# A change to a kernel

A Trainium2 kernel in raw Bass. Each change is traced through the code before it is run; then its result is given, and at the end why.

## The inputs

From the reference program:

~~~python
D_MODEL = 2048
BATCH = 1
SEQ = 256
DEPTH = 2
N_META = 16
N_A = DEPTH // 2
N_B = DEPTH - N_A
HG_KDIM = 128
HG_HEADS = D_MODEL // HG_KDIM
HG_FDIM = HG_HEADS * HG_KDIM
HG_VDIM = D_MODEL // HG_HEADS
CHUNK = 64
FOX_HEADS = 16
FOX_HDIM = D_MODEL // FOX_HEADS
Q_BLOCK = 128
EPS = 1e-6
MASK_VALUE = -1e30
DEPTH_2 = 1
HYENA_WIDTH = 1024
HYENA_ORDER = 2
HYENA_EMB = 33
HYENA_FILTER_HIDDEN = 64
HYENA_FAST_DECAY = 0.3
HYENA_SLOW_DECAY = 1.5
HYENA_TARGET = 1e-2
MLSTM_WIDTH = 1024
MLSTM_HEADS = 4
MLSTM_HEAD_DIM = MLSTM_WIDTH // MLSTM_HEADS
MLSTM_CHUNK = 128
N_MLSTM_GATES = 4 * MLSTM_HEADS
SHORT_CONV = 3
SHORT_CONV_CH = 3 * HYENA_WIDTH + 2 * MLSTM_WIDTH
IN_COLS = SHORT_CONV_CH + 2 * MLSTM_WIDTH + N_MLSTM_GATES + 2 * D_MODEL
FFN_HIDDEN = -(-8 * D_MODEL // (3 * 256)) * 256
RMS_EPS = 1e-6
_drawn_inputs = setup_inputs
def setup_inputs(seed=0):
    out = dict(first_inputs(seed))
    for name, value in second_inputs(seed + 1).items():
        if name != "x":
            out[name + "_2"] = value
    return out
def setup_inputs(seed=0):
    import zlib
    import numpy as np
    out = dict(_drawn_inputs(seed))
    spreads = {}
    factors = {'gamma_lb': 6.844,
     'a_norm': 3.129,
     'a_out_norm': 4.174,
     'kv_norm': 8.0,
     'fox_b_f': 4.451,
     'fox_k_norm': 8.0,
     'b_norm': 8.0,
     'b_q_norm': 8.0,
     'filt_freq1_2': 30.072,
     'filt_freq2_2': 30.968,
     'norm1_w_2': 8.0,
     'w_in_2': 3.483,
     'conv_w_2': 3.466,
     'conv_b_2': 64.0,
     'filt_w1_2': 3.624,
     'filt_b1_2': 4.386,
     'filt_w2_2': 3.616,
     'filt_b2_2': 8.0,
     'filt_w3_2': 3.584,
     'hyena_bias_2': 5.976,
     'mlstm_gate_bias_2': 64.0,
     'w_branch_a_2': 3.52,
     'w_branch_b_2': 64.0,
     'w_out_2': 3.473,
     'norm2_w_2': 64.0,
     'w_gate_up_2': 33.992,
     'w_down_2': 34.008}
    for name, (base, spread) in spreads.items():
        noise = np.random.default_rng([zlib.crc32(name.encode()), seed]).standard_normal(out[name].shape)
        drawn = base * np.exp(spread * noise) if base else spread * noise
        out[name] = jnp.asarray(drawn.astype(out[name].dtype))
    for name, factor in factors.items():
        out[name] = (out[name] * factor).astype(out[name].dtype)
    return out
~~~

## The kernel

This version passes the check below. Parts that the changes do not touch are left out, as marked.

~~~python
from contextlib import ExitStack
import numpy as np
import concourse.bass as bass
from concourse import mybir
F32 = mybir.dt.float32
F32R = mybir.dt.float32r
U32 = mybir.dt.uint32
ALU = mybir.AluOpType
ACT = mybir.ActivationFunctionType
X = mybir.AxisListType.X
P = 128
D = 2048
NT = D // P
META, SEQ = 16, 256
T = META + SEQ
HEADS = 16
HW = 1024
HT = HW // P
MH = 4
# ... lines 20 to 30 left out
for _name, _w in (("a_norm", NT), ("a_out_norm", NT), ("kv_norm", NT), ("k_norm", NT), ("b_norm", NT),
# ... lines 32 to 42 left out
class Product:
# ... lines 44 to 52 left out
    def first(self, gg, c):
        return self.c0 + gg * self.k_chunks + c
    def slot(self, gg, c):
        return self.first(gg, c) % RING
    def index(self, p, gg, c):
        return p * (2 * self.k_chunks) + self.first(gg, c)
    def landings(self, p, gg, c):
        return p * (2 * self.k_chunks // RING) + (self.first(gg, c) // RING + 1)
# ... lines 61 to 96 left out
        before = self.prologue + sum(a + b for a, b in self.fills[:i])
# ... lines 98 to 104 left out
def layout():
# ... lines 106 to 112 left out
    p["b_in"] = Columns(2 * HEADS, META, SEQ)
# ... lines 114 to 122 left out
def program(nc, stream, h_in, params, consts, masks_a, mask_fox, mask_ml, dft, windows, z_pos, w1, w2, w3, out):
# ... lines 124 to 126 left out
    pieces = {"a_in": 4, "a_out": 4, "kv": 4, "b_in": 4, "b_out": 4, "w2": 4, "branches": 4, "out2": 4,
              "gate_up": 4}
    piece0, x_split = {}, {}
    total = 0
    for name, n in pieces.items():
        piece0[name], total = total, total + n
        x_split[name] = total
    with ExitStack() as ctx:
        sems = {}
        def S(name):
            if name not in sems:
                sems[name] = ctx.enter_context(nc.semaphore(name))
            return sems[name]
        def sb(stack, name, shape, dt=F32):
            return stack.enter_context(nc.sbuf_tensor(name, shape, dt))
        raw = [sb(ctx, f"raw{i}", [P, CHUNK]) for i in range(RING)]
        hi = [sb(ctx, f"hi{i}", [P, CHUNK], F32R) for i in range(RING)]
        lo = [sb(ctx, f"lo{i}", [P, CHUNK], F32R) for i in range(RING)]
        H = sb(ctx, "H", [P, NT, T])
        par = sb(ctx, "par", [P, NPARAM])
        cst = sb(ctx, "cst", [P, 288])
        small = sb(ctx, "small", [P, 2, T])
        eps_t = sb(ctx, "eps_t", [P, 1])
        ident_r = sb(ctx, "ident_r", [P, HEADS], F32R)
        h2T = sb(ctx, "h2T", [FILT, SEQ])
        ident = cst[:, 0:128]
        ones = cst[:, 128:256]
# ... lines 154 to 159 stand in the diff
            return cst[0:rows, i:i + 1].to_broadcast([rows, P])
        with ExitStack() as ph:
            m_VT = sb(ph, "m_VT", [P, 2, HW])
            m_NM = [sb(ph, f"m_NM{s}", [P, 2, SEQ]) for s in range(2)]
            m_W = [sb(ph, f"m_W{s}", [P, 2, SEQ]) for s in range(2)]
            m_P = [sb(ph, f"m_P{s}", [P, 2, SEQ]) for s in range(2)]
            MR = sb(ph, "MR", [MH, 2, 6, SEQ])
        with ExitStack() as ph:
            y_win = sb(ph, "y_win", [P, 2, 2, 512])
            y_FB = sb(ph, "y_FB", [P, 2, 2, 512])
            y_SUM = sb(ph, "y_SUM", [P, 2, 512])
            y_K = sb(ph, "y_K", [P, 2, 2, 512])
            y_U = sb(ph, "y_U", [P, 2, 512])
        with ExitStack() as ph:
# ... lines 174 to 189 left out
            gam = sb(ph, "gam", [P, 7, NT])
            dec = sb(ph, "dec", [P, HEADS, 5])
        with ExitStack() as ph:
            BK = sb(ph, "BK", [P, NT, T])
            BV = sb(ph, "BV", [P, NT, T])
            BQ = sb(ph, "BQ", [P, NT, SEQ])
            BZ = sb(ph, "BZ", [P, NT, SEQ])
            fox_m = sb(ph, "fox_m", [P, 416])
            F_row = sb(ph, "F_row", [HEADS, 6, T])
            F_parts = sb(ph, "F_parts", [P, 2, 416], F32R)
            b_FQ = sb(ph, "b_FQ", [P, 2 * HEADS])
            b_gq = sb(ph, "b_gq", [P, NT])
            b_PT = [sb(ph, f"b_PT{s}", [P, 640]) for s in range(2)]
            b_st = sb(ph, "b_st", [P, 2, 3, 2])
# ... lines 204 to 214 stand in the diff
                with ExitStack() as late:
                    b_VT = [sb(late, f"b_VT{s}", [P, 384]) for s in range(2)]
                    b_L = [sb(late, f"b_L{s}", [P, 416]) for s in range(2)]
        with ExitStack() as ph:
            MG = sb(ph, "MG", [P, 2 * NT, SEQ])
            HY = sb(ph, "HY", [P, 3 * HT, SEQ])
            MO = sb(ph, "MO", [P, HT, SEQ])
            with ExitStack() as sub:
                MV = sb(sub, "MV", [P, HT, SEQ])
                QK = sb(sub, "QK", [P, 2 * HT, SEQ])
                ml_m = sb(sub, "ml_m", [P, 2, 2, SEQ])
                dftm = sb(sub, "dftm", [P, 4, 2, SEQ])
                m_C = sb(sub, "m_C", [P, 16])
            with ExitStack() as sub:
                w3_0 = sb(sub, "w3_0", [FILT, 4, 512])
                y_T = [sb(sub, f"y_T{s}", [P, 2, 512]) for s in range(2)]
                w3_1 = sb(sub, "w3_1", [FILT, 4, 512])
            w3_t = (w3_0, w3_1)
        with ExitStack() as ph:
            with ExitStack() as sub:
                g_scratch = sb(sub, "g_scratch", [P, NT, SEQ])
# ... lines 236 to 244 left out
        for name in ("a_in", "a_out", "kv", "b_in", "b_out", "w2", "out2", "gate_up"):
# ... lines 246 to 248 left out
        prod["b_in"].full_rms = True
# ... lines 250 to 259 left out
        def follow(eng, q, chunk, before, parts, mid=lambda: None, at=2, early={}):
            def group(p, gg, then):
                for c in range(q.k_chunks):
                    if then is before and c in early:
                        early[c]()
# ... lines 265 to 304 left out
        def _(gp):
            gp.dma_start(a_m[:, :, :], masks_a).then_inc(S("masks_a_landed"), 16)
            def fold_squares(i, scratch, n):
                for half in range(2):
                    gp.wait_ge(S("squares"), 4 * i + 2 * half + 2)
                    t = scratch[:, 8 * half:8 * half + 4, 0:n]
                    gp.tensor_tensor(t, t, scratch[:, 8 * half + 4:8 * half + 8, 0:n], ALU.add)\
                        .then_inc(S("squares_adding"), 1)
                gp.wait_ge(S("squares_adding"), 3 * (i - 1) + 2)
                t = scratch[:, 0:4, 0:n]
                gp.tensor_tensor(t, t, scratch[:, 8:12, 0:n], ALU.add).then_inc(S("squares_adding"), 1)
                gp.wait_ge(S("squares_adding"), 3 * (i - 1) + 3)
                t = scratch[:, 0:2, 0:n]
                gp.tensor_tensor(t, t, scratch[:, 2:4, 0:n], ALU.add).then_inc(S("squares_folded"), 1)
            for h in range(HEADS):
                gp.wait_ge(S("a_exp"), 4 * (h + 1))
                w = a_W[h % 2]
                gp.tensor_tensor(w[:, 2, :], AF[:, h, :], w[:, 2, :], ALU.mult).then_inc(S("a_state_in"), 1)
                gp.tensor_tensor(AB[:, h, :], AQ[:, h, :], AB[:, h, :], ALU.mult).then_inc(S("a_state_in"), 1)
            fold_squares(1, AB, T)
            gp.wait_ge(S("xl_ready"), x_split["kv"])
            gp.dma_start(fox_m[:, :], mask_fox).then_inc(S("mask_fox_landed"), 16)
            gp.wait_ge(S("xl_ready"), x_split["b_in"])
# ... lines 328 to 333 stand in the diff
            fold_squares(2, MG, SEQ)
            w3_halves = w3.rearrange("p (b h n) -> h p b n", h=2, n=512)
            gp.wait_ge(S("m_vt"), 4)
            gp.dma_start(w3_0[:, :, :], w3_halves[0]).then_inc(S("w3_landed0"), 16)
            gp.wait_ge(S("m_num"), 2 * MH)
            gp.dma_start(y_win[:, :, :, :], windows[:, :, :, 0:512]).then_inc(S("window_landed0"), 16)
            gp.wait_ge(S("m_out"), MH)
            gp.dma_start(w3_1[:, :, :], w3_halves[1]).then_inc(S("w3_landed1"), 16)
            gp.wait_ge(S("y_windowed"), 4 * 2)
            gp.dma_start(y_win[:, :, :, :], windows[:, :, :, 512:1024]).then_inc(S("window_landed1"), 16)
            fold_squares(3, g_scratch, SEQ)
        @block.scalar
        def _(act):
            n_self = [0]
            def own(ins, name=None, count=None):
                if name is None:
                    n_self[0] += 1
                name, count = name or "act_own", count or n_self[0]
                ins.then_inc(S(name), 1)
                act.wait_ge(S(name), count)
# ... lines 354 to 373 left out
            def squares(q, scratch, tok0, n):
                act.activation(scratch[:, 4 * q:4 * q + 4, 0:n], H[:, 4 * q:4 * q + 4, tok0:tok0 + n],
                               ACT.Square).then_inc(S("squares"), 1)
            def scaled_input(name, i, scratch, tok0, n):
# ... lines 378 to 382 left out
                if i[1] is not None:
                    for q in range(4):
                        act.wait_ge(S("xl_ready"), piece0[name] + q + 1)
                        squares(q, scratch, tok0, n)
            def rms(i, n):
                act.wait_ge(S("sum_ready"), i + 1)
                act.activation(small[:, 0, 0:n], PS[:, sum_bank[i], 0:n], ACT.Sqrt, bias=eps_t[:, :], scale=1.0 / D)\
# ... lines 390 to 408 left out
            def a_first_sums():
# ... lines 410 to 412 left out
                act.activation(gam[:, 3:5, :], gam[:, 1:3, :], ACT.Exp).then_inc(S("gam_exp"), 1)
            def first(do, after):
# ... lines 415 to 420 left out
            def with_log(p, gg):
                quarter = 2 * (p - 4) + gg
                act.wait_ge(S("a_forget"), 4 * quarter + 4)
                act.activation(AB[:, 4 * quarter:4 * quarter + 4, :], AF[:, 4 * quarter:4 * quarter + 4, :],
                               ACT.Ln).then_inc(S("a_log"), 1)
            tail = follow(act, q, chunk, lambda: None,
                          [(2, first(a_first_sums, through(q, AQ, 0, ACT.Silu, "a_act"))),
                           (2, through(q, AF, 2, ACT.Sigmoid, "a_act")), (2, with_log)], early=a_early)
            def a_exps(h):
                w = a_W[h % 2]
                act.wait_ge(S("a_diff"), 4 * (h + 1))
                own(act.activation(w[:, 1, :], w[:, 0, :], ACT.Exp, scale=-1.0), "a_exp", 4 * h + 1)
                act.activation(w[:, 0, :], w[:, 0, :], ACT.Exp).then_inc(S("a_exp"), 1)
                act.activation(w[:, 2, :], w[:, 2, :], ACT.Exp).then_inc(S("a_exp"), 1)
                act.activation(AB[:, h, :], AB[:, h, :], ACT.Exp).then_inc(S("a_exp"), 1)
            def a_out_copy(h):
                act.wait_ge(S("a_o"), h + 1)
                act.activation(AF[:, h, :], PS[:, 7, 0:T], ACT.Square).then_inc(S("a_oe"), 1)
# ... lines 439 to 445 left out
            def a_inverse(g):
                act.wait_ge(S("a_var"), 4 * g + 4)
                v = AF[:, 4 * g:4 * g + 4, :]
                own(act.activation(v, v, ACT.Ln, bias=eps_t[:, :], scale=1.0 / P))
                act.activation(v, v, ACT.Exp, scale=-0.5).then_inc(S("a_inv"), 1)
# ... lines 451 to 460 left out
            own(act.activation(dec[:, :, :], AB[:, :, 15::64], ACT.Exp), "a_decay", 1)
# ... lines 462 to 493 left out
                a_out_copy(HEADS - 1)
                a_silu(3)
                a_split(2)
            def a_end():
                a_variance(HEADS - 1)
                a_inverse(3)
            follow(act, prod["a_out"], chunk, lambda: None, [(2, nothing)],
                   early={3: a_last, 4: a_rest, 5: a_end, 6: lambda: a_split(3)})
            follow(act, prod["kv"], chunk, lambda: scaled_input("kv", (1, 1), AB, 0, T), [(4, nothing)],
                   lambda: rms(1, T))
            mini(prod["fl"])
            def b_mid():
                act.wait_ge(S("f_abs"), 1)
# ... lines 507 to 547 stand in the diff
            def b_split(g):
                act.wait_ge(S("b_y"), 4 * g + 4)
                act.activation(XH[:, 4 * g:4 * g + 4, 0:SEQ], BZ[:, 4 * g:4 * g + 4, :], ACT.Copy)\
                    .then_inc(S("xh_ready"), 1)
            def b_pt_copy(h):
                act.wait_ge(S("b_pt"), h + 1)
                if h >= 2:
                    act.wait_ge(S("b_o"), h - 1)
                act.activation(b_PT[h % 2][:, 0:384], PS[:, 6, 0:384], ACT.Copy).then_inc(S("b_pta"), 1)
# ... lines 557 to 562 stand in the diff
                act.wait_ge(S("b_vt"), i + 1)
                if i >= 2:
                    act.wait_ge(S("b_o"), i - 1)
                act.activation(b_VT[s][:, 0:256], PS[:, 5, 128:384], ACT.Copy).then_inc(S("b_v"), 1)
                act.activation(b_VT[s][0:16, 256:384], PS[0:16, 5, 0:128], ACT.Copy).then_inc(S("b_v"), 1)
                for k in B_PLAN.prepared[i][0]:
                    prep(z0 + k)
                if i >= 1:
                    b_pt_copy(i - 1)
                act.wait_ge(S("b_max"), 2 * (i + 1))
                act.activation(b_L[s][:, 0:144], b_L[s][:, 0:144], ACT.Exp, bias=b_st[:, s, 0, 0:1],
                               accum_out=b_st[:, s, 1, 0:1]).then_inc(S("b_exp"), 1)
                act.activation(b_L[s][:, 144:416], b_L[s][:, 144:416], ACT.Exp, bias=b_st[:, s, 0, 1:2],
                               accum_out=b_st[:, s, 1, 1:2]).then_inc(S("b_exp"), 1)
# ... lines 577 to 587 left out
            follow(act, prod["b_out"], chunk, lambda: None, [(2, nothing)],
                   early={3: b_last, 4: lambda: b_split(2), 6: lambda: b_split(3)})
# ... lines 590 to 598 left out
            def mixers():
                act.wait_ge(S("m_gates_scaled"), 1)
                for d in range(2):
                    for k in range(2):
                        r = 32 * (2 * d + k)
                        act.activation(MR[:, d, k, :], small[r:r + MH, 0, 0:SEQ], ACT.Identity,
                                             bias=pc("gate_b", 0, slice(r, r + MH))).then_inc(S("m_gates"), 1)
                act.wait_ge(S("m_abs"), 1)
                own(act.activation(MR[:, :, 3, :], MR[:, :, 2, :], ACT.Exp, scale=-1.0))
                act.activation(MR[:, :, 3, :], MR[:, :, 3, :], ACT.Ln, bias=ones[0:MH, 0:1]).then_inc(S("m_ln"), 1)
# ... lines 609 to 613 left out
                act.activation(MR[:, :, 1, :], MR[:, :, 3, :], ACT.Exp).then_inc(S("m_floor"), 1)
# ... lines 615 to 617 left out
                for n in range(2 * MH + 1):
                    if n < 2 * MH:
# ... lines 620 to 623 left out
                        for st in range(2):
                            k = 8 * d + 4 * st + h
                            act.activation(m_W[s][:, st, :], m_NM[s][:, st, :], ACT.Exp, bias=m_C[:, k:k + 1])\
# ... lines 627 to 653 left out
            follow(act, prod["br_b"], chunk, mixers, [(2, nothing)], at=3, early={2: tail_w2})
# ... lines 655 to 683 left out
        def _(dve):
            n_self = [0]
            def own(ins, name=None, count=None):
                if name is None:
                    n_self[0] += 1
                name, count = name or "dve_own", count or n_self[0]
                ins.then_inc(S(name), 1)
                dve.wait_ge(S(name), count)
# ... lines 692 to 696 left out
            def chunk(q, p, gg, c):
# ... lines 698 to 700 left out
                dve.tensor_tensor(lo[s][:, :], raw[s][:, :], hi[s][:, :].bitcast(F32), ALU.subtract)\
                    .then_inc(lo_ready, 1)
            def prep(k):
                dve.wait_ge(hi_ready, k + 1)
                dve.wait_ge(chunk_used, k + 1)
                dve.tensor_tensor(lo[k % RING][:, :], raw[k % RING][:, :], hi[k % RING][:, :].bitcast(F32),
                                  ALU.subtract).then_inc(lo_ready, 1)
# ... lines 708 to 720 left out
            def gained(k, gain, scratch, tok0, n):
                for t in range(4 * k, 4 * k + 4):
                    dve.tensor_scalar(scratch[:, t, 0:n], H[:, t, tok0:tok0 + n], pc(gain, t), None, ALU.mult)\
# ... lines 724 to 741 left out
            def lo_piece(name, k, src, n):
                dve.wait_ge(S("xh_ready"), piece0[name] + k + 1)
                dve.tensor_tensor(XL[:, 4 * k:4 * k + 4, 0:n], src, XH[:, 4 * k:4 * k + 4, 0:n].bitcast(F32),
                                  ALU.subtract).then_inc(S("xl_ready"), 1)
            def rms(i, n):
                dve.wait_ge(S("rms_ready"), i + 1)
                own(dve.reciprocal(small[:, 1, 0:n], small[:, 0, 0:n]))
# ... lines 749 to 752 left out
            dve.memset(eps_t[:, :], EPS).then_inc(S("eps_set"), 1)
            dve.wait_ge(S("params_landed"), 16)
            rows = slice(0, FILT)
            def filter_argument(layer):
                dve.wait_ge(S("f_mm"), layer + 1)
                own(dve.tensor_scalar(f_t[:, 0, :], PS[rows, 4, 0:SEQ], pc(f"filt_b{layer + 1}", 0, rows),
                                      pc(f"filt_f{layer + 1}", 0, rows), ALU.add, ALU.mult))
# ... lines 760 to 783 left out
            def a_first_sums():
# ... lines 785 to 787 left out
                dve.tensor_tensor(gam[:, 1, :], g0, gam[:, 0, :], ALU.subtract).then_inc(S("gam_diff"), 1)
                dve.tensor_tensor(gam[:, 2, :], g1, gam[:, 0, :], ALU.subtract).then_inc(S("gam_diff"), 1)
                dve.wait_ge(S("gam_exp"), 1)
                own(dve.tensor_tensor(gam[:, 0, :], gam[:, 3, :], gam[:, 4, :], ALU.add))
                own(dve.reciprocal(gam[:, 0, :], gam[:, 0, :]))
# ... lines 793 to 814 left out
            tail = follow(dve, q, chunk, lambda: None, [(2, with_sums), (2, scaled(q, AF, 2)), (2, forget)], early=a_early)
            def a_diffs(h):
# ... lines 817 to 822 left out
                dve.tensor_tensor(w[:, 0, META:].rearrange("p (c t) -> p c t", c=4), chunks, middle, ALU.subtract)\
                    .then_inc(S("a_diff"), 1)
                dve.tensor_copy(w[:, 0, 0:META], AB[:, h, 0:META]).then_inc(S("a_diff"), 1)
                dve.tensor_tensor(w[:, 2, META:].rearrange("p (c t) -> p c t", c=4), last, chunks, ALU.subtract)\
                    .then_inc(S("a_diff"), 1)
                dve.tensor_tensor(w[:, 2, 0:META], AB[:, h, META - 1:META].to_broadcast([P, META]), AB[:, h, 0:META],
                                  ALU.subtract).then_inc(S("a_diff"), 1)
# ... lines 830 to 874 left out
            def a_finish(g):
                dve.wait_ge(S("a_inv"), g + 1)
                for h in range(4 * g, 4 * g + 4):
                    own_last(dve.scalar_tensor_tensor(out=AQ[:, h, :], in0=AQ[:, h, :], scalar=pc("a_out_norm", h),
# ... lines 879 to 926 left out
            tail = follow(dve, prod["a_out"], chunk, lambda: None, [(2, residual(prod["a_out"], "kv_norm", AB, 0, T))],
                          early={3: a_last, 4: lambda: a_split(2), 5: a_end, 6: lambda: a_split(3)})
# ... lines 929 to 936 left out
            tail_kv = follow(dve, q, chunk, kv_input, [(2, scaled(q, BK, 0)), (2, scaled(q, BV, 2))], kv_mid)
            mini(prod["fl"])
            q = prod["b_in"]
            def b_input():
# ... lines 941 to 944 left out
                scaled_input("b_in", "b_norm", BN, META, SEQ, 0)
                own(dve.tensor_scalar(F_row[:, 0, :], F_row[:, 0, :], pc("b_f", 0, slice(0, HEADS)), None, ALU.add))
                dve.scalar_tensor_tensor(out=F_row[:, 1, :], in0=F_row[:, 0, :], scalar=-1.0, in1=F_row[:, 0, :],
                                         op0=ALU.mult, op1=ALU.max).then_inc(S("f_abs"), 1)
                dve.tensor_scalar(b_gq[:, :], par[:, COLS["q_norm"]:COLS["q_norm"] + NT], float(P) ** -0.5, None, ALU.mult)\
                    .then_inc(S("b_gq"), 1)
            q = prod["b_in"]
            def b_mid():
                dve.wait_ge(S("f_ln"), 1)
                own(dve.scalar_tensor_tensor(out=F_row[:, 4, :], in0=F_row[:, 0, :], scalar=0.0, in1=F_row[:, 3, :],
                                             op0=ALU.min, op1=ALU.subtract))
                own(dve.tensor_tensor_scan(F_row[:, 5, :], ones[0:HEADS, 0:1].to_broadcast([HEADS, T]), F_row[:, 4, :], 0.0,
                                           ALU.mult, ALU.add), "f_sum", 1)
                own(dve.tensor_scalar(F_row[:, 1, :], F_row[:, 5, :], -1.0, None, ALU.mult), "f_sum", 2)
                for a, b in ((0, 144), (144, 416)):
                    own(dve.tensor_copy(F_parts[0:HEADS, 0, a:b], F_row[:, 1, 0:b - a]))
                    dve.tensor_tensor(F_parts[0:HEADS, 1, a:b], F_row[:, 1, 0:b - a], F_parts[0:HEADS, 0, a:b].bitcast(F32),
                                      ALU.subtract).then_inc(S("f_parts"), 1)
                dve.tensor_copy(ident_r[:, :], ident[:, 0:HEADS]).then_inc(S("f_parts"), 1)
            rs_b = small[:, 1, META:T].unsqueeze(1).to_broadcast([P, 2, SEQ])
            def b_pair(dst, m, tile, name):
# ... lines 966 to 985 stand in the diff
                    dve.wait_ge(S("b_o"), h - 1)
                dve.tensor_copy(b_PT[h % 2][0:16, 384:640], PS[0:16, 7, 0:256]).then_inc(S("b_ptb"), 1)
            def b_logits(h):
                s = h % 2
                dve.wait_ge(S("b_s"), h + 1)
                if h == 0:
                    dve.wait_ge(S("mask_fox_landed"), 16)
                if h >= 2:
                    dve.wait_ge(S("b_pt"), h - 1)
                for i, (a, b) in enumerate(((0, 144), (144, 416))):
                    dve.scalar_tensor_tensor(out=b_L[s][:, a:b], in0=PS[:, 4, a:b],
                                             scalar=b_FQ[:, HEADS * i + h:HEADS * i + h + 1],
                                             in1=fox_m[:, a:b], op0=ALU.add, op1=ALU.add).then_inc(S("b_logit"), 1)
                dve.wait_ge(S("b_logit"), 2 * (h + 1))
                for i, (a, b) in enumerate(((0, 144), (144, 416))):
                    dve.tensor_reduce(b_st[:, s, 0, i:i + 1], b_L[s][:, a:b], X, ALU.max, negate=True)\
                        .then_inc(S("b_max"), 1)
            def b_probs(h):
                s = h % 2
                dve.wait_ge(S("b_exp"), 2 * (h + 1))
                own(dve.reciprocal(b_st[:, s, 2, :], b_st[:, s, 1, :]))
                for i, (a, b) in enumerate(((0, 144), (144, 416))):
                    dve.tensor_scalar(b_L[s][:, a:b], b_L[s][:, a:b], b_st[:, s, 2, i:i + 1], None, ALU.mult)\
                        .then_inc(S("b_p"), 1)
            def b_product(h):
                dve.wait_ge(S("b_o"), h + 1)
                dve.wait_ge(S("b_act"), h // 2 + 1)
                dve.tensor_tensor(BZ[:, h, :], PS[:, 7, SEQ:2 * SEQ], BZ[:, h, :], ALU.mult).then_inc(S("b_y"), 1)
            def b_split(g):
# ... lines 1015 to 1022 stand in the diff
                for s in range(2):
                    own_last(dve.memset(b_VT[s][:, 256:384], 0.0))
                own_wait()
                dve.sem_inc(S("b_cleared"), 1)
            prep(q.c0)
            prep(q.c0 + 1)
            b_input()
            prep(q.c0 + 2)
            prep(q.c0 + 3)
            for k in range(2 * HEADS):
                if k % 4 == 0 and k:
                    b_pair(BQ, k // 4 - 1, 0, "b_q")
                if k == 1:
                    b_clear()
                if k == 2:
# ... lines 1038 to 1061 stand in the diff
                    b_pt_copy(i - 1)
                b_logits(i)
                for k in B_PLAN.prepared[i][1]:
                    prep(z0 + k)
                b_probs(i)
                for m in B_PLAN.pairs_at(i):
                    if m < HEADS // 2 - 1:
                        b_pair(BZ, m, HEADS, "b_z")
                if 1 <= i < HEADS - 1:
                    b_product(i - 1)
            def b_last():
                b_pair(BZ, HEADS // 2 - 1, HEADS, "b_z")
                b_split(0)
                b_pt_copy(HEADS - 1)
# ... lines 1076 to 1080 left out
            tail_b = follow(dve, prod["b_out"], chunk, lambda: None,
                            [(2, residual(prod["b_out"], "norm1", MG, META, SEQ))],
                            early={3: b_last, 4: b_rest, 6: lambda: b_split(3)})
# ... lines 1084 to 1121 left out
            def mlstm():
# ... lines 1123 to 1130 left out
                own(dve.scalar_tensor_tensor(out=MR[:, :, 1, :], in0=MR[:, :, 1, :], scalar=0.0, in1=MR[:, :, 3, :],
                                             op0=ALU.min, op1=ALU.subtract))
                one = ones[0:MH, 0:1].to_broadcast([MH, SEQ])
# ... lines 1134 to 1137 left out
                own(dve.tensor_tensor(MR[:, :, 0, :], MR[:, :, 0, :], MR[:, :, 2, :], ALU.subtract), "m_cr", 1)
# ... lines 1139 to 1141 left out
                own(dve.tensor_tensor(MR[:, :, 3, :], MR[:, :, 5, :], MR[:, :, 2, :], ALU.subtract))
# ... lines 1143 to 1168 left out
                dve.reciprocal(MR[:, :, 2, :], MR[:, :, 0, :]).then_inc(S("m_rden"), 1)
# ... lines 1170 to 1182 left out
            def hyena():
                def windowed(u):
# ... lines 1185 to 1195 left out
                    dve.tensor_tensor(y_FB[:, 0, :, :], y_FB[:, 0, :, :], y_FB[:, 1, :, :], ALU.subtract)\
                        .then_inc(S("y_sums"), 1)
                def spectra_product(u):
# ... lines 1199 to 1203 left out
                    for part in range(n_parts):
# ... lines 1205 to 1212 left out
                        own(dve.tensor_tensor(t0, t0, t1, ALU.subtract), "y_spectrum", 2 * (u + part) + 1)
# ... lines 1214 to 1218 left out
                def gated(u):
                    half, o = u // 2, u % 2
                    dve.wait_ge(S("y_inv"), u + 1)
                    for j in range(4):
                        t = 4 * half + j
                        own_last(dve.scalar_tensor_tensor(out=HY[:, t, :], in0=HY[:, t, :],
                                                          scalar=pc("hyena_bias", HT * o + t),
# ... lines 1226 to 1264 left out
            tail_b = follow(dve, prod["br_b"], chunk, mixers, [(2, branch(prod["br_b"], False))], at=3,
                            early={2: tail_w2})
# ... lines 1267 to 1277 left out
            def gate_up(p, gg):
# ... lines 1279 to 1281 left out
                else:
# ... lines 1283 to 1287 left out
                    dve.tensor_tensor(GL[:, bass.ds(p * 4, 4), :], g_p[:, :, :],
                                      GH[:, bass.ds(p * 4, 4), :].bitcast(F32), ALU.subtract).then_inc(S("gl_ready"), 1)
# ... lines 1290 to 1299 left out
        def _(pe):
            def passes(bank, n, w_hi, w_lo, x_hi, x_lo, start, stop):
                pe.matmul(PS[:, bank, 0:n], w_hi, x_hi, start=start, stop=False)
                pe.matmul(PS[:, bank, 0:n], w_hi, x_lo, start=False, stop=False)
                return pe.matmul(PS[:, bank, 0:n], w_lo, x_hi, start=False, stop=stop)
            def product(q, xh=XH, xl=XL, between={}, pieces=None):
                def pair(p, first):
                    for gg in range(2):
                        pe.wait_ge(bank_free[gg], p + (q.use0[gg] + 1))
                        for c in range(q.k_chunks):
                            s = q.slot(gg, c)
                            pe.wait_ge(lo_ready, q.index(p, gg, c) + (RING + 1))
                            for kk in range(2):
                                k = 2 * c + kk
                                x = q.x_tile + k
                                if first and gg == 0 and k % pieces[2] == 0:
# ... lines 1316 to 1322 left out
                            if first and gg == 0 and c in between:
                                between[c]()
                if pieces is None:
                    pieces = ("xl_ready", q.x_ready, 4)
# ... lines 1327 to 1340 left out
            def columns(q, chunk, bank, col0, kks=range(8), pieces=None):
# ... lines 1342 to 1346 left out
                for kk in kks:
                    k = 8 * c + kk
                    if pieces is not None and k % 4 == 0:
                        pe.wait_ge(S("xl_ready"), pieces + k // 4 + 1)
                    col = slice(128 * kk, 128 * kk + 128)
                    dst = PS[:, bank, col0:col0 + q.tokens]
# ... lines 1353 to 1358 left out
            def squares_sum_first():
                pe.wait_ge(S("consts_landed"), 16)
                pe.wait_ge(S("squares_summed"), 3)
                for k in range(4):
                    ins = pe.matmul(PS[:, sum_bank[0], 0:T], ones, AV[:, k, :], start=k == 0, stop=k == 3)
                ins.then_inc(S("sum_ready"), 1)
            def squares_sum(i, scratch, n):
# ... lines 1366 to 1370 left out
                for k in range(tiles_left):
# ... lines 1372 to 1375 left out
                    ins = pe.matmul(PS[:, sum_bank[i], 0:n], ones, scratch[:, k, 0:n], start=k == 0,
# ... lines 1377 to 1383 left out
            def filter_layer_1():
                pe.wait_ge(S("mlp_landed"), 48)
                pe.wait_ge(bank_free[1], prod["b_in"].use0[1] + 1)
# ... lines 1387 to 1439 left out
            def a_norms(h):
# ... lines 1441 to 1443 left out
                pe.matmul(PS[:, 5, 0:T], ones, AF[:, h, :], start=True, stop=True).then_inc(S("a_osum"), 1)
            def a_gate_units(first, n):
                for u in range(first, first + n):
# ... lines 1447 to 1451 left out
                return first + n
# ... lines 1453 to 1460 left out
                if i >= 1:
                    a_states(i - 1)
                if i >= 2:
                    a_norms(i - 2)
                done = a_gate_units(done, A_PLAN.fills[i][1])
            a_outputs(HEADS - 2)
            a_states(HEADS - 1)
            def a_next_last():
                a_norms(HEADS - 2)
                a_outputs(HEADS - 1)
            pe.wait_ge(S("a_zout"), HEADS)
            product(prod["a_out"], between={0: a_next_last, 1: lambda: a_norms(HEADS - 1)})
            product(prod["kv"], between={5: lambda: squares_sum(1, AB, T)})
            mini(prod["fl"])
# ... lines 1475 to 1507 stand in the diff
                for blk, (a, b, _) in enumerate(blocks):
                    ins = pe.transpose(PS[0:b - a, 5, 128 * blk:128 * blk + 128], BV[:, h, a:b], ident)
                ins.then_inc(S("b_vt"), 1)
            def b_scores(h):
# ... lines 1512 to 1517 stand in the diff
                for k in range(2):
                    pe.matmul(PS[:, 4, 0:416], pick_r(h), F_parts[:, k, :], start=k == 0, stop=False)
                for i, (a, b) in enumerate(((0, 144), (144, 416))):
                    ins = pe.matmul(PS[:, 4, a:b], BQ[:, h, 128 * i:128 * i + 128], BK[:, h, 0:b - a], start=False,
                                    stop=i == 1)
                ins.then_inc(S("b_s"), 1)
            def b_turn(h):
# ... lines 1525 to 1530 stand in the diff
                pe.transpose(PS[0:16, 7, 128:256], L[:, 144:160], ident)
                pe.transpose(PS[:, 6, 256:384], L[:, 288:416], ident)
                pe.transpose(PS[:, 6, 0:128], L[:, 16:144], ident)
                pe.transpose(PS[:, 6, 128:256], L[:, 160:288], ident).then_inc(S("b_pt"), 1)
            def b_outputs(h):
                vt, pt = b_VT[h % 2], b_PT[h % 2]
                pe.wait_ge(S("b_pta"), h + 1)
                pe.wait_ge(S("b_ptb"), h + 1)
                pe.wait_ge(S("b_v"), 2 * (h + 1))
                if h >= 1:
                    pe.wait_ge(S("b_y"), h)
                pe.matmul(PS[:, 7, SEQ:2 * SEQ], vt[:, 256:384], pt[:, 384:640], start=True, stop=False)
                pe.matmul(PS[:, 7, SEQ:2 * SEQ], vt[:, 0:128], pt[:, 0:256], start=False, stop=False)
                pe.matmul(PS[:, 7, SEQ + 128:2 * SEQ], vt[:, 128:256], pt[:, 256:384], start=False, stop=True)\
                    .then_inc(S("b_o"), 1)
            def b_query_bank(chunk):
                m = chunk // 4
                if chunk == 0:
                    pe.wait_ge(bank_free[0], q.use0[0] + 1)
                elif chunk % 4 == 0 and m >= 2:
                    pe.wait_ge(S("b_q"), m - 1)
                return 2 + m % 2, SEQ * (chunk // 2 % 2)
            def b_gate_units(first, n):
                for u in range(first, first + n):
                    chunk = u // 2
                    m = chunk // 4
                    if u % 8 == 0:
                        if m < 2:
                            pe.wait_ge(S("b_q"), HEADS // 2 - 1 + m)
                        else:
                            pe.wait_ge(S("b_z"), m - 1)
                    columns(q, 2 * HEADS + chunk, 2 + m % 2, SEQ * (chunk // 2 % 2), range(4 * (u % 2), 4 * (u % 2) + 4))
# ... lines 1563 to 1581 stand in the diff
                ins = pe.transpose(PS[:, 4, HEADS * i:HEADS * i + HEADS], F_row[:, 5, a:b], ident[0:HEADS, 0:HEADS])
# ... lines 1583 to 1589 stand in the diff
                if i >= 1:
                    b_turn(i - 1)
                done = b_gate_units(done, B_PLAN.fills[i][1])
                if i >= 1:
                    b_outputs(i - 1)
            b_turn(HEADS - 1)
            pe.wait_ge(S("b_z"), HEADS // 2)
            product(prod["b_out"], between={1: lambda: b_outputs(HEADS - 1)})
            product(prod["w2"], between={5: lambda: squares_sum(2, MG, SEQ)})
            mini(prod["gates"])
            for gg in range(2):
                pe.wait_ge(bank_free[gg], prod["br_b"].use0[gg] + (1 if gg else 0))
            for b in range(4):
                for k in range(4):
# ... lines 1604 to 1635 left out
            for n in range(2 * MH):
# ... lines 1637 to 1643 left out
                for st in range(2):
                    pe.matmul(PS[0:16, 6 + d, 0:SEQ], one_hot(h), w[:, st, :], start=h == 0 and st == 0,
# ... lines 1646 to 1656 left out
            def y_spectrum(bank, m, src):
                for f in range(2):
                    for k in range(2):
                        ins = pe.matmul(PS[:, bank + f, :], dftm[:, m, k, 128 * f:128 * f + 128], src[:, k, :],
# ... lines 1661 to 1781 left out
def lay_out(v):
# ... lines 1783 to 1798 left out
    for name, key in (("a_norm", "a_norm"), ("a_out_norm", "a_out_norm"), ("kv_norm", "kv_norm"), ("k_norm", "fox_k_norm"),
# ... lines 1800 to 1823 left out
~~~

## The check

Each version is built for the chip and then run in the instruction-level simulator with its race detector on. The run must end, and the outputs must be finite and agree with the reference within bounds. A version can fail by a data race, a semaphore race, a deadlock, NaN or inf, wrong values, a read of memory that it has not written, or a refusal by the build. The simulator fills memory that was never written with NaN and refuses most reads of bytes that still belong to an earlier tile. The race detector takes semaphore waits and drains, with what follows from them, as order. Queue order serves between TensorE's matmuls and transposes, except in the row-tile case below; on another engine it does not order a compute instruction's write after an earlier compute instruction's read, whatever the distance. It also counts as data races, when nothing orders them, two engines on one PSUM bank and 32-partition quadrant, reads included; two matmuls from different row tiles of one tiling mode into one bank and quadrant; and two Pool instructions in which different Q7 cores both read or both write the same 16 partitions, the cores being counted from each operand's start partition. A wait on an engine's compute instruction covers its earlier compute instructions. Most reads of SBUF or PSUM bytes last written under another tensor's name are refused, padding included.

## Change 1, to the kernel above

~~~diff
--- before.py
+++ after.py
@@ -154,6 +154,11 @@
         PS = ctx.enter_context(nc.psum_tensor("PS", [P, 8, 512], F32))
         def pc(name, i, rows=slice(0, P)):
             return par[rows, COLS[name] + i:COLS[name] + i + 1]
+        def b_roots(batch, n):
+            t = b_N[:, :, :].rearrange("p h t -> p (h t)") if batch % 2 else BZ[:, :, :].rearrange("p h t -> p (h t)")
+            return t[:, 0:8 * n].rearrange("p (h t) -> p h t", h=8)
+        def b_squared(n):
+            return (BK, n, T) if n < HEADS else (BQ, n - HEADS, SEQ)
         def one_hot(i):
             return cst[:, 256 + 15 - i:256 + 31 - i]
         def pick(i, rows):
@@ -204,11 +209,9 @@
             with ExitStack() as sub:
                 BN = sb(sub, "BN", [P, NT, T])
             with ExitStack() as sub:
-                b_R = sb(sub, "b_R", [P, 2, T + SEQ], F32R)
-                b_rms = sb(sub, "b_rms", [HEADS, 2, T + SEQ])
+                b_N = sb(sub, "b_N", [P, 8, T])
                 with ExitStack() as early:
                     b_KS = [sb(early, f"b_KS{s}", [P, T]) for s in range(2)]
-                    b_QS = [sb(early, f"b_QS{s}", [P, 2, SEQ]) for s in range(2)]
                     zp = sb(early, "zp", [EMB, SEQ])
                     f_w = sb(early, "f_w", [FILT, 2, FILT])
                     f_t = sb(early, "f_t", [FILT, 2, SEQ])
@@ -328,6 +331,13 @@
             gp.dma_start(zp[:, :], z_pos).then_inc(S("mlp_landed"), 16)
             gp.dma_start(f_w[0:EMB, 0, :], w1).then_inc(S("mlp_landed"), 16)
             gp.dma_start(f_w[:, 1, :], w2).then_inc(S("mlp_landed"), 16)
+            for n in range(2 * HEADS):
+                x, h, w = b_squared(n)
+                if n >= HEADS and n % 2 == 0:
+                    gp.wait_ge(S("b_q"), h // 2 + 1)
+                if n >= 2:
+                    gp.wait_ge(S("b_sum"), n - 1)
+                gp.tensor_tensor(b_KS[n % 2][:, 0:w], x[:, h, :], x[:, h, :], ALU.mult).then_inc(S("b_sq"), 1)
             gp.wait_ge(S("xl_ready"), x_split["w2"])
             gp.dma_start(ml_m[:, :, :, :], mask_ml).then_inc(S("mask_ml_landed"), 16)
             gp.dma_start(dftm[:, :, :, :], dft).then_inc(S("dft_landed"), 16)
@@ -507,41 +517,33 @@
                 own(act.activation(F_row[:, 2, :], F_row[:, 1, :], ACT.Exp, scale=-1.0))
                 act.activation(F_row[:, 3, :], F_row[:, 2, :], ACT.Ln, bias=ones[0:HEADS, 0:1]).then_inc(S("f_ln"), 1)
             q = prod["b_in"]
-            def b_key_square(h):
-                if h == 0:
-                    act.wait_ge(S("xl_ready"), x_split["b_in"])
-                if h >= 2:
-                    act.wait_ge(S("b_ksum"), h - 1)
-                act.activation(b_KS[h % 2][:, :], BK[:, h, :], ACT.Square).then_inc(S("b_ksq"), 1)
-            def b_query_squares(m):
-                act.wait_ge(S("b_q"), m + 1)
-                if m >= 2:
-                    act.wait_ge(S("b_qsum"), m - 1)
-                act.activation(b_QS[m % 2][:, :, :], BQ[:, 2 * m:2 * m + 2, :], ACT.Square).then_inc(S("b_qsq"), 1)
-            def b_root(bank, sums, a, b):
-                act.wait_ge(S(sums[0]), sums[1])
-                act.activation(b_rms[:, 0, a:b], PS[0:HEADS, bank, 0:b - a], ACT.Sqrt, bias=eps_t[0:HEADS, :],
-                               scale=1.0 / P).then_inc(S("b_rms"), 1)
+            def b_log(n):
+                act.wait_ge(S("b_sum"), n + 1)
+                if n == HEADS:
+                    act.wait_ge(S("b_kn"), 8)
+                if n == HEADS + 8:
+                    act.wait_ge(S("b_kn"), HEADS)
+                w = b_squared(n)[2]
+                ins = act.activation(b_roots(n // 8, w)[:, n % 8, :], PS[:, n % 2, 0:w], ACT.Ln, bias=eps_t[:, :],
+                                     scale=1.0 / P)
+                ins.then_inc(S("b_log"), 1)
+                if n % 8 == 7:
+                    act.wait_ge(S("b_log"), n + 1)
+                    t = b_roots(n // 8, w)
+                    act.activation(t, t, ACT.Exp, scale=-0.5).then_inc(S("b_root"), 1)
             prep(q.c0)
             prep(q.c0 + 1)
             scaled_input("b_in", (2, None), BN, META, SEQ)
             prep(q.c0 + 2)
             prep(q.c0 + 3)
             for k in range(2 * HEADS):
-                m, c = k // 4, k % 4
-                if k < HEADS:
-                    b_key_square(k)
                 if k == 2:
                     b_mid()
                 if k in (8, 14):
                     filter_sine(k // 14)
-                if c == 1 and m >= 1:
-                    b_query_squares(m - 1)
-                if k == HEADS:
-                    b_root(0, ("b_ksum", HEADS), 0, T)
+                if 1 <= k < 2 * HEADS - 1:
+                    b_log(k - 1)
                 prep(q.c0 + k + 4)
-            b_query_squares(HEADS // 2 - 1)
-            b_root(1, ("b_qsum", HEADS // 2), T, T + SEQ)
             def b_gate(m):
                 act.wait_ge(S("b_z"), m + 1)
                 act.activation(BZ[:, 2 * m:2 * m + 2, :], BZ[:, 2 * m:2 * m + 2, :], ACT.Silu).then_inc(S("b_act"), 1)
@@ -557,6 +559,8 @@
             z0 = q.c0 + 2 * HEADS
             for k in B_PLAN.first_preps:
                 prep(z0 + k)
+            b_log(2 * HEADS - 2)
+            b_log(2 * HEADS - 1)
             act.wait_ge(S("b_cleared"), 1)
             for i in range(HEADS):
                 s = i % 2
@@ -966,20 +970,16 @@
                 dve.wait_ge(chunk_used, q.done(tile + 2 * m + 1))
                 dve.tensor_tensor(dst[:, 2 * m:2 * m + 2, :], PS[:, 2 + m % 2, :].rearrange("p (a t) -> p a t", a=2), rs_b,
                                   ALU.mult).then_inc(S(name), 1)
-            def b_inverse(count, a, b):
-                dve.wait_ge(S("b_rms"), count)
-                own(dve.reciprocal(b_rms[:, 1, a:b], b_rms[:, 0, a:b]))
-                own(dve.tensor_copy(b_R[0:HEADS, 0, a:b], b_rms[:, 1, a:b]))
-                dve.tensor_tensor(b_R[0:HEADS, 1, a:b], b_rms[:, 1, a:b], b_R[0:HEADS, 0, a:b].bitcast(F32), ALU.subtract)\
-                    .then_inc(S("b_rrms"), 1)
             def b_key_norm(h):
-                dve.wait_ge(S("b_kspread"), h + 1)
-                dve.scalar_tensor_tensor(out=BK[:, h, :], in0=BK[:, h, :], scalar=pc("k_norm", h), in1=PS[:, 0, 0:T],
-                                         op0=ALU.mult, op1=ALU.mult).then_inc(S("b_kn"), 1)
+                dve.wait_ge(S("b_root"), h // 8 + 1)
+                dve.scalar_tensor_tensor(out=BK[:, h, :], in0=BK[:, h, :], scalar=pc("k_norm", h),
+                                         in1=b_roots(h // 8, T)[:, h % 8, :], op0=ALU.mult, op1=ALU.mult)\
+                    .then_inc(S("b_kn"), 1)
             def b_query_norm(h):
-                dve.wait_ge(S("b_qspread"), h + 1)
-                dve.scalar_tensor_tensor(out=BQ[:, h, :], in0=BQ[:, h, :], scalar=b_gq[:, h:h + 1], in1=PS[:, 1, 0:SEQ],
-                                         op0=ALU.mult, op1=ALU.mult).then_inc(S("b_qn"), 1)
+                dve.wait_ge(S("b_root"), h // 8 + 3)
+                dve.scalar_tensor_tensor(out=BQ[:, h, :], in0=BQ[:, h, :], scalar=b_gq[:, h:h + 1],
+                                         in1=b_roots(h // 8 + 2, SEQ)[:, h % 8, :], op0=ALU.mult, op1=ALU.mult)\
+                    .then_inc(S("b_qn"), 1)
             def b_pt_copy(h):
                 dve.wait_ge(S("b_pt"), h + 1)
                 if h >= 2:
@@ -1015,8 +1015,7 @@
                 lo_piece("b_out", g, BZ[:, 4 * g:4 * g + 4, :], SEQ)
             def b_clear():
                 dve.wait_ge(S("xl_ready"), x_split["b_in"])
-                for t in (F_parts, b_R):
-                    own(dve.memset(t[:, :, :].bitcast(F32), 0.0))
+                own(dve.memset(F_parts[:, :, :].bitcast(F32), 0.0))
                 for s in range(2):
                     own(dve.memset(b_PT[s][:, 384:640], 0.0))
             def b_clear_late():
@@ -1038,24 +1037,23 @@
                     b_mid()
                 if k in (8, 14):
                     filter_argument(k // 14)
-                if k == HEADS + 1:
-                    b_inverse(1, 0, T)
-                if k >= HEADS + 2:
-                    b_key_norm(k - HEADS - 2)
+                for first, norm in ((10, b_key_norm), (HEADS + 2, b_key_norm), (HEADS + 10, b_query_norm)):
+                    if first <= k < first + 4:
+                        h = 2 * (k - first) + (8 if first == HEADS + 2 else 0)
+                        norm(h)
+                        norm(h + 1)
                 prep(q.c0 + k + 4)
             b_pair(BQ, HEADS // 2 - 1, 0, "b_q")
-            for h in (HEADS - 2, HEADS - 1):
-                b_key_norm(h)
             dve.wait_ge(S("f_t"), 1)
             dve.tensor_copy(b_FQ[:, :], PS[:, 4, 0:2 * HEADS]).then_inc(S("f_q"), 1)
             dve.wait_ge(S("f_q"), 1)
-            b_inverse(2, T, T + SEQ)
             b_clear_late()
             z0 = q.c0 + 2 * HEADS
             for k in B_PLAN.first_preps:
                 prep(z0 + k)
             for i in range(HEADS):
-                b_query_norm(i)
+                if i >= 8:
+                    b_query_norm(i)
                 for k in B_PLAN.prepared[i][0]:
                     prep(z0 + k)
                 if i >= 1:
@@ -1475,33 +1473,12 @@
             q = prod["b_in"]
             def pick_r(h):
                 return ident_r[:, h:h + 1].to_broadcast([P, P])
-            def b_key_sum(h):
-                pe.wait_ge(S("b_ksq"), h + 1)
-                pe.matmul(PS[0:HEADS, 0, 0:T], one_hot(h), b_KS[h % 2][:, :], start=h == 0, stop=h == HEADS - 1)\
-                    .then_inc(S("b_ksum"), 1)
-            def b_query_sums(m):
-                pe.wait_ge(S("b_qsq"), m + 1)
-                for j in range(2):
-                    h = 2 * m + j
-                    ins = pe.matmul(PS[0:HEADS, 1, 0:SEQ], one_hot(h), b_QS[m % 2][:, j, :], start=h == 0, stop=h == HEADS - 1)
-                ins.then_inc(S("b_qsum"), 1)
-            def b_key_spread(h):
-                if h == 0:
-                    pe.wait_ge(S("b_rrms"), 1)
-                    pe.wait_ge(S("f_parts"), 3)
-                else:
-                    pe.wait_ge(S("b_kn"), h)
-                for k in range(2):
-                    ins = pe.matmul(PS[:, 0, 0:T], pick_r(h), b_R[:, k, 0:T], start=k == 0, stop=k == 1)
-                ins.then_inc(S("b_kspread"), 1)
-            def b_query_spread(h):
-                if h == 0:
-                    pe.wait_ge(S("b_rrms"), 2)
-                else:
-                    pe.wait_ge(S("b_qn"), h)
-                for k in range(2):
-                    ins = pe.matmul(PS[:, 1, 0:SEQ], pick_r(h), b_R[:, k, T:T + SEQ], start=k == 0, stop=k == 1)
-                ins.then_inc(S("b_qspread"), 1)
+            def b_sum(n):
+                w = b_squared(n)[2]
+                pe.wait_ge(S("b_sq"), n + 1)
+                if n >= 2:
+                    pe.wait_ge(S("b_log"), n - 1)
+                pe.matmul(PS[:, n % 2, 0:w], ones, b_KS[n % 2][:, 0:w], start=True, stop=True).then_inc(S("b_sum"), 1)
             def b_values(h):
                 if h >= 1:
                     pe.wait_ge(S("b_v"), 2 * h)
@@ -1512,6 +1489,7 @@
                 pe.wait_ge(S("b_qn"), h + 1)
                 pe.wait_ge(S("b_kn"), h + 1)
                 if h == 0:
+                    pe.wait_ge(S("f_parts"), 3)
                     pe.wait_ge(S("f_q"), 1)
                 else:
                     pe.wait_ge(S("b_logit"), 2 * h)
@@ -1525,6 +1503,7 @@
                 L = b_L[h % 2]
                 pe.wait_ge(S("b_p"), 2 * (h + 1))
                 if h >= 1:
+                    pe.wait_ge(S("b_y"), min(h, HEADS - 2))
                     pe.wait_ge(S("b_pta"), h)
                     pe.wait_ge(S("b_ptb"), h)
                 pe.transpose(PS[0:16, 7, 0:128], L[:, 0:16], ident)
@@ -1563,19 +1542,15 @@
                 return first + n
             for k in range(2 * HEADS):
                 columns(q, k, *b_query_bank(k), pieces=q.x_ready if k < 2 else None)
-                if k < HEADS:
-                    b_key_sum(k)
+                if k < 2 * HEADS - 2:
+                    b_sum(k)
                 if k == 5:
                     filter_layer_1()
                 if k == 11:
                     filter_layer_2()
-                if k % 4 == 2 and k >= 4:
-                    b_query_sums(k // 4 - 1)
-                if k >= HEADS + 1:
-                    b_key_spread(k - HEADS - 1)
             done = b_gate_units(0, 2)
-            b_key_spread(HEADS - 1)
-            b_query_sums(HEADS // 2 - 1)
+            b_sum(2 * HEADS - 2)
+            b_sum(2 * HEADS - 1)
             pe.wait_ge(bank_free[1], q.use0[1] + 1)
             pe.wait_ge(S("f_sum"), 1)
             for i, (a, b) in enumerate(((16, 144), (144, 272))):
@@ -1583,7 +1558,6 @@
             ins.then_inc(S("f_t"), 1)
             done = b_gate_units(done, B_PLAN.prologue - done)
             for i in range(HEADS):
-                b_query_spread(i)
                 b_values(i)
                 done = b_gate_units(done, B_PLAN.fills[i][0])
                 b_scores(i)
~~~

### Trace

1. Hunks in order.
 - Helpers: `b_roots` is a view of 8 rows of `b_N` (odd batch) or `BZ` (even batch). `b_squared` maps n 0..15 to `BK` and 16..31 to `BQ`.
 - Allocation: `b_R`, `b_rms` and `b_QS` go; `b_N` [P, 8, T] comes.
 - Pool: 32 squares into `b_KS[n % 2]`; waits `b_q` and `b_sum`, increments `b_sq`.
 - ACT: `b_log` reads banks 0/1, writes roots, increments `b_log` and `b_root`.
 - DVE: norms read SBUF roots, now at k = 10..13, 18..21, 26..29 and i >= 8; `b_inverse` and the `b_R` clear go.
 - PE: `b_sum` replaces the sums and spreads; `f_parts` wait moves to `b_scores`; `b_turn` gains a `b_y` wait.

2. Space. Removed: 4224 + 4224 + 4096 bytes. Added: 8 * 272 * 4 = 8704. `early` is now 2176 + 1024 + 512 + 2048 = 5760 and `late` is 3072 + 3328 = 6400, so the sub-stack peaks at 15104, under its old 18304 and under `BN`'s 17408. Space shrinks.

3. Operands. Pool multiplies SBUF by SBUF into SBUF; the Trainium skill bars it only from PSUM. All start at partition 0, so each Q7 core keeps its own 16 partitions. `ones` by `b_KS` is fp32 into at most 272 columns of one bank. The root view ends at 8 * 272 = 2176 of `BZ`'s 4096 elements, and exactly at `b_N`'s 2176. All legal.

4. Pool's sources. Does `BK` exist at n = 0? The block follows `gp.wait_ge(S("xl_ready"), x_split["b_in"])`, whose increments come from DVE `lo_piece`. The removed `b_key_square(0)` used this same wait for `BK`, but the reason it serves lies in `b_input`'s partly omitted lines; `tail_kv` is made before it and `xl_ready` is incremented inside it. Queries: n = 16 waits `b_q` 1, n = 28 waits 7, n = 30 waits 8; each pair m covers heads 2m and 2m + 1. In order.

5. `b_KS` ring. Pool n = 2 waits `b_sum` 1, i.e. sum 0 has read slot 0; n = 31 waits 30, i.e. sum 29. PE sum n waits `b_sq` n + 1. The bytes lie in old `BN`, whose readers are finished when `xl_ready` reaches `x_split["b_in"]` (the DVE subtract itself waited `xh_ready`). Closed both ways.

6. Banks 0 and 1. PE sum n writes bank n % 2 after `b_log` n - 1, meaning log n - 2 has been read; ACT log n waits `b_sum` n + 1. While ACT reads bank 0, PE may write bank 1 or columns in banks 2/3. Could bank 1, now touched at k = 1, still hold earlier work? Sum 1 waits for Pool, which waited for DVE's whole b_in input, behind DVE's earlier evacuations, and chunk 0 waited `bank_free[0]`. No overlap appears.

7. Roots. Batch 0 goes to `BZ`, batch 1 to `b_N`, batch 2 to `BZ` with rows of 256, batch 3 to `b_N`. Exp after n = 7 waits `b_log` 8, so its read on the same engine is ordered. Overwrites: n = 16 waits `b_kn` 8 (key norms 0..7 have read `BZ`); n = 24 waits `b_kn` 16. Every byte Exp reads was written by its own eight logs under the same name. First use of `BZ` is earlier than before; log 0 follows sum 0 on PE, which follows Pool's `fold_squares(1, AB, T)`, PE's earlier reads and DVE's input. Phase-A readers are behind it.

8. `BZ` against the gates. DVE query norms 0..7 read `BZ` at k = 26..29; DVE later writes it through `b_pair(BZ, ...)`, and issue order on DVE does not order that write. Is there a wait? `dve.wait_ge(S("f_q"), 1)` waits on a DVE copy issued after those norms, so it covers them. Ordered.

9. Norm sources. Key norm h waits `b_root` h // 8 + 1 (1 or 2), query norm h waits 3 or 4, matching batches 0..3. The in-place write to `BK` or `BQ` follows Pool's read by the chain root, log, sum, sq; the same chain orders DVE's own `BQ` write before its read. k = 10..13 gives h 0..7, k = 18..21 gives 8..15, k = 26..29 gives 0..7; i = 8..15 does the rest. All 16 of each, once.

10. Deadlock. ACT at k = 8 does `filter_sine(0)`, then log 7 (PE sum 7). DVE at k = 10 waits `b_root` 1, needing only ACT k = 8. ACT at k = 17 waits `b_kn` 8, DVE k = 13. DVE at k = 18 waits root 2, ACT k = 16. ACT at k = 25 waits `b_kn` 16, DVE k = 21. DVE at k = 26 waits root 3, ACT k = 24, which needs sum 23 and `b_q` 4, from DVE k = 16. PE chunk k needs preps from iteration k - 4. Every edge points back.

11. End of that loop. PE runs gate units 0 and 1, then sums 30 and 31. Sum 30 needs `b_q` 8, from `b_pair(BQ, 7)` right after DVE's loop, which needs chunk 31, already issued. Sum 31 needs `b_log` 30, log 29, inside ACT's loop. ACT does `first_preps` before logs 30 and 31; might those preps need PE progress blocked on those logs? PE's prologue gate units and scores 0..7 need no root 4: norms 0..7 used root 3. No cycle; `b_root` 4 is wanted only by DVE, from i = 8 on.

12. `late` over `early`. `b_clear_late` lost the wait inside `b_inverse(2, ...)`. What orders its memset of `b_VT` after reads of `b_KS`, `zp`, `f_w` and `f_t`? DVE's `f_t` semaphore wait follows PE's transposes, issued after sum 31, so PE's reads are done. Sum 31 also waited log 29, after ACT's `filter_sine(1)` at k = 14. ACT waits `b_cleared` before writing `b_VT`. Covered.

13. Bank 7. Early query norms remove a delay: `b_scores(i)` no longer implies product i - 2 for i < 8. `b_turn(h)` writes bank 7 while `b_product(h - 1)` reads its upper half, and the Trainium skill makes that a collision at any address of the bank and quadrant. The new `pe.wait_ge(S("b_y"), min(h, HEADS - 2))`: h = 1 waits 1 (product 0, DVE i = 1); h = 14 waits 14 (product 13, i = 14). For h = 15 it waits 14, leaving product 14; but DVE's loop stops at product 13, and `b_pt_copy(HEADS - 1)` in `b_last` waits `b_pt` 16, which is turn 15 finished. `b_rest`, mostly omitted, comes after it. `b_outputs(15)` waits `b_y` 15.

14. Other waits lost. Banks 4, 5, 6 keep `b_logit`, `b_v`, `b_pta`; gate banks keep `b_z`. `f_parts` has exactly three increments and is waited at h = 0. Bank 4's transposes follow `filter_argument(1)`, since sum 31 implies `b_q` 8, a DVE instruction after k = 14. Each new semaphore has one incrementing engine.

15. Values. The ones matmul puts sum of squares on all partitions; Ln(sum / P + eps), then Exp with -0.5, is the reciprocal root the sqrt and reciprocal gave. `a_inverse` uses the same formula. The Trainium skill's table errors of order 1e-5 are small.

16. Weighing. No fault found. The riskiest new access is `BZ` as root scratch beside the gate writes, closed by `dve.wait_ge(S("f_q"), 1)`; next is bank 7, closed by the `b_y` wait. Remaining doubt sits in omitted lines such as `b_rest`. The forecast is a pass.

Verdict before the run: it passes the check (chance of passing: 88 in 100).

### Result

The version passed the check. It also gave the right result on a Trainium2 chip.

## Why change 1 passed

A near version failed with a data race:

~~~text
PsumBankConflict: PSUM bank conflict (core 0): PE WRITE(PS) and the earlier DVE READ(PS) both use PSUM bank 7, partitions 0-31, and nothing orders them: the earlier instruction is DVE instruction #768 and engine PE is only synchronized with DVE instructions through #767.
Prior Instruction I-4836 : DVE TensorTensor wait:S[b_act]>=1 out=[dt.float32@BZ_set:[[4096, 128], [1, 256]]] in=[dt.float32@PS_set+3840:[[4096, 128], [1, 256]], dt.float32@BZ_set:[[4096, 128], [1, 256]]] op=AluOpType.mult  update:S[b_y]++1
[cut]
~~~

From that version to this one:

~~~diff
--- before.py
+++ after.py
@@ -1504,4 +1504,5 @@
                 pe.wait_ge(S("b_p"), 2 * (h + 1))
                 if h >= 1:
+                    pe.wait_ge(S("b_y"), min(h, HEADS - 2))
                     pe.wait_ge(S("b_pta"), h)
                     pe.wait_ge(S("b_ptb"), h)
~~~

Bank 7 is shared. `b_turn(h)` transposes into `PS[0:16, 7, ...]`, while `b_product(h - 1)` on DVE reads `PS[:, 7, SEQ:2 * SEQ]`. The PSUM page states the deciding rule: two engines on one bank and quadrant collide, whatever the address.

Before the change, DVE ran `b_query_norm(i)` at the head of each pass, after product i - 2. The `b_qn` wait in `b_scores(i)` therefore put that product before turn i - 1. Change 1 moves the first eight query norms ahead of the loop, so for i < 8 this cover is gone. The `b_p` wait covers `b_probs(h)`, but product h - 1 is issued after it in the same pass. `b_outputs` waits `b_y` only after the turn.

The near version lacks `pe.wait_ge(S("b_y"), min(h, HEADS - 2))` and fails exactly there. DVE #768 reads `PS_set+3840`, which is 7 * 512 + 256, and updates `b_y`; `BZ_set` without an offset and `b_act` >= 1 make it product 0. The printed message does not name the PE write; it is likely turn 1.

Turn 15 may wait only for 14: DVE issues product 14 after the loop, and `b_last` first waits for turn 15 through `b_pt_copy(HEADS - 1)`.

The trace in hindsight. Step 13 decided it: it found the delay lost for i < 8 and closed it with the `b_y` wait, and the near version's message shows that same access pair kind. The passing run settles, for the simulator, the doubts that rested on left-out lines: step 4 (when `BK` is complete), steps 6 and 7 (earlier users of bank 1 and of `BZ`), step 11 (the preps ahead of logs 30 and 31) and step 13 (`b_rest`). The chip run separately gave the right result.

To carry over. When instructions are hoisted out of a loop, list which waits of other engines were ordered only through their place in that loop, and check each shared PSUM bank and quadrant for a direct wait in its stead, including one the last trips can still meet.
